# A change to a kernel

A Trainium2 kernel in raw Bass. Each change is traced through the code before it is run; then its result is given, and at the end why.

## The inputs

From the reference program:

~~~python
D_MODEL = 1024
BATCH = 1
SEQ = 512
DEPTH = 1
NSA_HEADS = 16
NSA_KV_GROUPS = 4
NSA_Q_PER_GROUP = NSA_HEADS // NSA_KV_GROUPS
NSA_HEAD_DIM = 64
CMP_BLOCK = 32
CMP_STRIDE = 16
CMP_HIDDEN = 4 * NSA_HEAD_DIM
SEL_BLOCK = 64
SEL_TOPK = 8
WINDOW = 512
Q_BLOCK = 64
SSM_D_INNER = 2 * D_MODEL
SSM_HEAD_DIM = 64
SSM_HEADS = SSM_D_INNER // SSM_HEAD_DIM
SSM_GROUPS = 4
SSM_STATE = 128
SSM_CONV = 4
SSM_CHUNK = 128
FFN_HIDDEN = 2816
FFN_CONV = 3
Q_W = NSA_HEADS * NSA_HEAD_DIM
KV_W = NSA_KV_GROUPS * NSA_HEAD_DIM
NSA_GATE_W = 3 * NSA_HEADS
SSM_BC_W = SSM_GROUPS * SSM_STATE
SSM_XBC_W = SSM_D_INNER + 2 * SSM_BC_W
IN_SIZES = (Q_W, KV_W, KV_W, KV_W, KV_W, KV_W, KV_W, NSA_GATE_W, SSM_D_INNER, SSM_XBC_W, SSM_HEADS, D_MODEL, D_MODEL)
IN_W = Q_W + 6 * KV_W + NSA_GATE_W + SSM_D_INNER + SSM_XBC_W + SSM_HEADS + 2 * D_MODEL
EPS = 1e-6
NEG_INF = -1e30
kernel_name = 'hybrid_nsa_ssd_convglu_block'
~~~

The reference program's inputs, by name, type and shape:

~~~text
x: float32 [1, 512, 1024]
norm1_w: float32 [1, 1024]
w_in: float32 [1, 1024, 9808]
nsa_q_gain: float32 [1, 64]
nsa_k_gain: float32 [1, 3, 64]
cmp_pe_k: float32 [1, 32, 64]
cmp_pe_v: float32 [1, 32, 64]
cmp_wk1: float32 [1, 2048, 256]
cmp_wk2: float32 [1, 256, 64]
cmp_wv1: float32 [1, 2048, 256]
cmp_wv2: float32 [1, 256, 64]
ssm_conv_w: float32 [1, 4, 3072]
ssm_conv_b: float32 [1, 3072]
ssm_dt_bias: float32 [1, 32]
ssm_a_log: float32 [1, 32]
ssm_d: float32 [1, 32]
ssm_norm_w: float32 [1, 2048]
w_proj_a: float32 [1, 1024, 1024]
w_proj_b: float32 [1, 2048, 1024]
w_out: float32 [1, 1024, 1024]
norm2_w: float32 [1, 1024]
ffn_w_up: float32 [1, 1024, 5632]
ffn_conv_w: float32 [1, 3, 5632]
ffn_conv_b: float32 [1, 5632]
ffn_w_down: float32 [1, 2816, 1024]
~~~

## The kernel

This version passes the check below. Parts that the changes do not touch are left out, as marked.

~~~python
from contextlib import ExitStack
import concourse.bass as bass
from concourse import mybir
F32 = mybir.dt.float32
F32R = mybir.dt.float32r
I32 = mybir.dt.int32
ALU = mybir.AluOpType
ACT = mybir.ActivationFunctionType
AX = mybir.AxisListType
ds = bass.ds
P = 128
T = 512
# ... lines 13 to 15 left out
G = 4
# ... lines 17 to 54 left out
    before = [v for v in range(u) if slot_of(v) == slot_of(u)]
# ... lines 56 to 77 left out
def program(nc, io, out, spill):
    with ExitStack() as ctx:
# ... lines 80 to 88 left out
        rstd = sb("rstd", [P, 32])
# ... lines 90 to 170 left out
        zs = sb("zs", [P, NT, T], c=ph1)
# ... lines 172 to 232 left out
        r_hi, r_lo, kcs_hi = sem("r_hi"), sem("r_lo"), sem("kcs_hi")
        tokn_ready, gcopy_ready, vcg_ready = sem("tokn_ready"), sem("gcopy_ready"), sem("vcg_ready")
        v_hi, v_lo, pT_hi, pcT_hi = (sem(n) for n in ("v_hi", "v_lo", "pT_hi_done", "pcT_hi_done"))
        o_half, o_fold, hb_ready, cb_ready = sem("o_half"), sem("o_fold"), sem("hb_ready"), sem("cb_ready")
        c_fill, c_rel, tap_done, xd_ready = sem("c_fill"), sem("c_rel"), sem("tap_done"), sem("xd_ready")
        s_fill, s_rel, c_sub, c_exp, pc_ready = (sem(n) for n in (
            "s_fill", "s_rel", "c_sub", "c_exp", "pc_ready"))
        p_exp, p_ready, pv_done = sem("p_exp"), sem("p_ready"), sem("pv_done")
        y_ready, z_ready, y_turned = sem("y_ready"), sem("z_ready"), sem("y_turned")
        o_stored, z_stored = [sem("o_stored0"), sem("o_stored1")], sem("z_stored")
        conv_done, xc_ready = sem("conv_done"), sem("xc_ready")
        am_ready, seg_fill, seg_exp, m_ready, ymm = (sem(n) for n in (
            "am_ready", "seg_fill", "seg_exp", "m_ready", "ymm"))
        am_lo, adt_split, qk_rooted, pcT_lo = sem("am_lo"), sem("adt_split"), sem("qk_rooted"), sem("pcT_lo")
        xdt_made, sq_summed = sem("xdt_made"), sem("sq_summed")
        xdt_ready, state_ready, yz_ready, ysq_done, yn_rstd, yn_ready = (sem(n) for n in (
            "xdt_ready", "state_ready", "yz_ready", "ysq_done", "yn_rstd", "yn_ready"))
        bar = [sem("phase1_over"), sem("phase2_over")]
        y_loaded = [sem(f"y_loaded{i}") for i in range(6)]
        yT_hi, yT_lo, xr_loaded = sem("yT_hi_done"), sem("yT_lo_done"), sem("xr_loaded")
        mrg_ready, m_hi, m_lo = sem("mrg_ready"), sem("m_hi"), sem("m_lo")
        x1T_fill, h2_hi, h2_lo, rrow_fill, rrow_ready = (sem(n) for n in (
            "x1T_fill", "h2_hi", "h2_lo", "rrow_fill", "rrow_ready"))
        x1_ready, x1_sumsq, x1_rstd, o_ready = (sem(n) for n in ("x1_ready", "x1_sumsq", "x1_rstd", "o_ready"))
        x1_acc, o_acc, out_done = sem("x1_acc"), sem("o_acc"), [sem(f"out_done{i}") for i in range(NT)]
        silu_u, u_conv, a_ready, a_hi, a_lo = (sem(n) for n in (
            "silu_u", "u_conv", "a_ready", "a_hi", "a_lo"))
        TP, TG = 7, 43
        SG = 8 * 3 + 1
        K_BACK, K_CS, K_CMP, K_XZ, K_BT, K_ST, K_YO = 0, 4, 11, 31, 35, 37, 40
        K_UNIT = [5, 8, 13, 16, 19, 22, 25, 28]
# ... lines 264 to 270 stand in the diff
        x1T_banks = (s0, s1, s2, ob)
        xT_banks = (s0, s1, s2, ob, tb[1], gb[1], tb[0], s0)
        def gate_tile(s):
            return chan[:, s, :] if s < 4 else xraw[:, s - 4, :] if s < EARLY_GATES else sg[:, s - EARLY_GATES, :]
        def conv_tile(q):
            return xcx[:, q, :] if q < 4 else xbc[:, q - 4, :]
        def raw_tile(q):
            return xraw[:, q, :] if q < 4 else bcraw[:, q - 4, :]
        def conv_col(g, q):
            return g * 4 + q if q < 4 else g + (16 if q == 4 else 20)
        def x_unit(g, q):
            if q >= 4:
                return U_GRP + GROUP_BLOCKS * g + (OB, OC)[q - 4]
            return X0_UNITS[q] if g == 0 else U_GRP + GROUP_BLOCKS * (g - 1) + OX + q
        def wide(t):
            return t[:, :, :].rearrange("p (a b) n -> p a (b n)", a=2)
        def rows_of(slot):
            cw, fw = io["ssm_conv_w"][0], io["ffn_conv_w"][0]
            return [((CW, cw.rearrange("w (b p) -> (w b) p", p=P), 96),
                     (CB_, io["ssm_conv_b"].rearrange("l (b p) -> (l b) p", p=P), 24)),
                    ((FW01, fw[0:2].rearrange("w (b p) -> (w b) p", p=P), 88),
                     (PEK, io["cmp_pe_k"][0].rearrange("(k a) d -> k (a d)", a=2), 16),
                     (PEV, io["cmp_pe_v"][0].rearrange("(k a) d -> k (a d)", a=2), 16)),
                    ((N1, io["norm1_w"].rearrange("l (b p) -> (l b) p", p=P), 8),
                     (N2, io["norm2_w"].rearrange("l (b p) -> (l b) p", p=P), 8),
                     (SN, io["ssm_norm_w"].rearrange("l (b p) -> (l b) p", p=P), 16),
                     (FW2, fw[2:3].rearrange("w (b p) -> (w b) p", p=P), 44),
                     (FBI, io["ffn_conv_b"].rearrange("l (b p) -> (l b) p", p=P), 44))][slot]
        def q_norm(eng, e, b):
            rs = rstd_qk[:, 8 * b:8 * b + 8]
            eng.tensor_tensor(tokn[e][:, :, :].rearrange("p i (a d) -> p (i a) d", a=2),
# ... lines 302 to 312 left out
        def _(sp):
            def load(u, parts):
                if u >= 2:
                    sp.wait_ge(w_lo, u - 1)
                for dst, src in parts:
                    sp.dma_start(dst, src).then_inc(w_loaded[u % 2], 16)
# ... lines 319 to 326 left out
            for i in range(NT):
                sp.dma_start(xt[:, i, :], x_v[:, i, :]).then_inc(x_loaded[i], 16)
            sides(0, w_in_cols(C_GATE, 48), 48, w_in_cols(C_DT, 80), 80)
            halves(1, w_in_cols(C_KC))
            sp.wait_ge(prow_zero, 1)
            for slot in range(2):
                for r0, src, n in rows_of(slot):
                    sp.dma_start(prow[r0:r0 + n, slot, :], src).then_inc(p_loaded, 16)
            for half in range(2):
                cols = slice(DH * half, DH * (half + 1))
                sp.dma_start(prow[QG:QG + 1, 0, cols], io["nsa_q_gain"]).then_inc(p_loaded, 16)
                sp.dma_start(prow[KG:KG + 3, 0, cols], io["nsa_k_gain"][0]).then_inc(p_loaded, 16)
            for q, name in enumerate(("ssm_dt_bias", "ssm_a_log")):
                sp.dma_start(drow[:, q, :], io[name].broadcast_to((P, SH))).then_inc(p_loaded, 16)
            sp.dma_start(drow[:, 2, :], io["ssm_d"].broadcast_to((P, SH))).then_inc(c_loaded, 16)
            halves(2, w_in_cols(C_KC + P))
            halves(3, w_in_cols(C_KC + 2 * P))
            def compressor(tiles, names):
                for tile, name in zip(tiles, names):
                    sp.dma_start(tile[:, :, :], io[name][0].rearrange("(k p) n -> p k n", p=P)).then_inc(c_loaded, 16)
            compressor(cw1[0:1], ("cmp_wk1",))
            halves(4, w_in_cols(C_KC + 3 * P))
            def qkv(u, g, b):
                if b < 2:
                    return halves(u, w_in_cols(g * 256 + (C_Q + P * b)))
                k, v = ((C_KS, C_VS), (C_KW, C_VW))[b - 2]
                sides(u, w_in_cols(g * DH + k, DH), DH, w_in_cols(g * DH + v, DH), DH)
            def wide_load(u, w, kq, h):
                v = w[2 * P * kq:2 * P * (kq + 1), D // 2 * h:D // 2 * (h + 1)].rearrange("(k p) n -> p k n", p=P)
                load(u, [(wide(wraw[u % 2])[:, kk, :], v[:, kk, :]) for kk in range(2)])
            def heads_rows(u, g, q):
                rows = slice(2 * P * q, 2 * P * (q + 1))
                dst = wide(wraw[u % 2])
                qw = io["w_in"][0, rows, C_Q + 256 * g:C_Q + 256 * (g + 1)]
                kv = io["w_in"][0, rows, C_KS:C_KS + 4 * 256].rearrange("(k p) (s n) -> p k s n", p=P, s=4)
                load(u, [(dst[:, :, 0:256], qw.rearrange("(k p) n -> p k n", p=P))] + [
                    (dst[:, kk, 256:512].rearrange("p (s n) -> p s n", s=4), kv[:, kk, :, DH * g:DH * (g + 1)])
                    for kk in range(2)])
            def z_rows(u, g, q):
                wide_load(u, io["w_in"][0, :, C_Z + 512 * g:C_Z + 512 * (g + 1)], q, 0)
            def x_in(u, g, q):
                halves(u, w_in_cols(g * 512 + (C_X + P * q)))
            def gate_unit(s):
                halves(s + (U_GAT - EARLY_GATES), w_in_cols(s * P + C_GA))
            qkv(5, 0, 0)
            qkv(6, 0, 1)
            compressor(cw1[1:2], ("cmp_wv1",))
            compressor(cw2, ("cmp_wk2", "cmp_wv2"))
            x_in(7, 0, 0)
            qkv(8, 0, 2)
# ... lines 377 to 384 stand in the diff
                                 ystage[32 * a:32 * (a + 1), c, :].rearrange("i (b t) -> i b t", t=32)).then_inc(z_stored, 16)
            for g in range(G):
                u0 = U_GRP + GROUP_BLOCKS * g
                halves(u0 + OB, w_in_cols(g * P + C_B))
                halves(u0 + OC, w_in_cols(g * P + C_C))
                for b in range(4):
                    if g < G - 1:
                        heads_rows(u0 + OQ + b, g + 1, b)
                    else:
# ... lines 394 to 406 stand in the diff
                sp.dma_start(yT[1][:, 4 * i:4 * i + 4, :].bitcast(F32),
                             spill[4 * i:4 * i + 4].rearrange("k p t -> p k t")).then_inc(y_loaded[i], 16)
            sp.wait_ge(bar[0], 2)
# ... lines 410 to 416 stand in the diff
                    y_rows(0)
                y_rows(s - EARLY_GATES - 4)
            for m in range(KD):
                for q in range(3):
                    if m == 0 and q < 2:
                        y_rows(4 + q)
                    w = (io["w_proj_a"], io["w_proj_b"], io["w_proj_b"])[q][0, D * (q // 2):D * (q // 2 + 1), :]
                    halves(m * 3 + (U_MRG + q), w[:, m * P:(m + 1) * P])
            def out_unit(q):
                wide_load(U_OUT + q, io["w_out"][0], q % 4, q // 4)
            out_unit(0)
            out_unit(1)
            out_unit(2)
            sp.wait_ge(bar[1], 2)
            sp.wait_ge(mm_done, U_OUT)
            for i in range(NT):
                sp.dma_start(xres[:, i, :], x_v[:, i, :]).then_inc(xr_loaded, 16)
                if i == 1:
                    out_unit(3)
            for q in range(4, KD):
                out_unit(q)
            for j in range(FB):
                for q in range(2):
                    halves(j * 2 + (U_UP + q), io["ffn_w_up"][0, :, j * P + F * q:j * P + F * q + P])
            out_v = out[0].rearrange("(i p) d -> p i d", p=P)
            def store(n):
                h, i = n // NT, n % NT
                sp.wait_ge(o_ready, n + 1)
                sp.dma_start(out_v[:, i, D // 2 * h:D // 2 * (h + 1)], otile[i][:, :]).then_inc(out_done[i], 16)
            for q in range(FB):
# ... lines 447 to 451 left out
            for half in range(2):
                sp.wait_ge(o_ready, 2 * NT + half)
                c0 = D // 4 * half
                sp.dma_start(out_v[:, NT - 1, D // 2 + c0:D // 2 + c0 + D // 4],
                             otile[NT - 1][:, c0:c0 + D // 4]).then_inc(out_done[NT - 1], 16)
            for i in range(NT):
                sp.wait_ge(out_done[i], 48 if i == NT - 1 else 32)
# ... lines 459 to 517 left out
        def _(pe):
# ... lines 519 to 591 left out
            def start():
                def columns(k, tiles):
# ... lines 594 to 597 left out
                    for i in tiles:
                        last = nc.tensor.transpose(xT_banks[k][:, P * i:P * (i + 1)], xt[:, i, P * k:P * (k + 1)],
                                                   ident[:, :])
                    if 2 in tiles:
# ... lines 602 to 678 left out
            for g in range(G):
# ... lines 680 to 683 left out
                def comp_scores(tiles):
# ... lines 685 to 687 left out
                    if tiles[0]:
                        fill(tau)
                    for i in tiles:
# ... lines 691 to 694 left out
                    if tiles[0]:
# ... lines 696 to 698 left out
                def scores(n):
                    r, br = n // 2, n % 2
                    for q, (bk, tiles) in enumerate(((s0, (3,)), (s1, (2,)), (s2, (1, 0)))):
                        if n:
                            pe.wait_ge(s_rel, g * SG + (3 * (n - 1) + q + 1))
                        for i in tiles:
# ... lines 705 to 829 left out
            def y_transposes(bs):
                pe.wait_ge(yn_ready, G * 4)
                for b in bs:
                    tau = tau_of(G, b)
                    transposes(tau, tau % 2, [(tb[tau % 2][:, P * c:P * (c + 1)], zs[:, c, P * b:P * (b + 1)])
# ... lines 835 to 911 left out
        def _(act):
# ... lines 913 to 936 left out
            def x_scale(i):
                act.wait_ge(x_rstd, 1 + i // 2)
                nc.scalar.activation(xt[:, i, :], xt[:, i, :], ACT.Copy, scale=rstd[:, i:i + 1]).then_inc(xn_ready[i], 1)
# ... lines 940 to 1012 left out
            act.wait_ge(hid_ready, 1)
            act.sem_inc(t_rel, 1)
            evac_x(0, 0)
            t_wait(3)
            nc.scalar.activation(hid[:, :, 0:NW], tb[1][:, :].rearrange("p (q n) -> p q n", q=4)[:, :, 0:NW],
                                 ACT.Copy).then_inc(t_rel, 1)
            t_wait(4)
            nc.scalar.activation(kv_c[:, :, :, :].rearrange("p q g d -> p (q g d)"), tb[0][0:NC, :], ACT.Copy).then_inc(t_rel, 1)
            evac_tokens(8, 0, True)
            evac_tokens(9, 1, True)
            t_wait(5)
            nc.scalar.activation(dec[:, :, :, :].rearrange("p q i h -> p (q i h)"), tb[1][:, 0:384], ACT.Exp).then_inc(t_rel, 1)
            evac_x(0, 1)
            evac_x(0, 2)
            t_wait(6)
            nc.scalar.activation(kcT[:, :, 0:NC], tb[0][:, 0:P].rearrange("p (g c) -> p g c", g=G)[:, :, 0:NC], ACT.Copy,
                                 scale=pcol[:, 0, KG:KG + 1]).then_inc(t_rel, 1)
            act.wait_ge(t_rel, TP)
            nc.scalar.activation(kcs[:, 0, :, :], kcT[:, :, :], ACT.Copy).then_inc(kcs_hi, 1)
            act.wait_ge(t_fill, TP)
            act.sem_inc(o_stored[0], 16)
            act.sem_inc(o_stored[1], 16)
            def comp_bias(g):
                for r in range(R):
                    nc.scalar.activation(cbias[:, :, r, :], negdist_c[:, :, :], ACT.Copy,
                                         scale=slopes[:, g * R + r:g * R + r + 1]).then_inc(cb_ready, 1)
            def spill_to(kt, src, stored):
                act.dma_start(spill[ds(kt, 1)].rearrange("a p t -> p (a t)"), src).then_inc(stored, 16)
            def y_square(g, c):
                act.wait_ge(yz_ready, g * 4 + (c + 1))
# ... lines 1043 to 1051 stand in the diff
                    tau = tau_of(G, b)
                    t_wait(tau)
                    nc.scalar.activation(ystage[:, b, :], tb[tau % 2][:, :], ACT.Copy,
                                         scale=pcol[:, 2, ds((G - 1) * 4 + (SN + b), 1)]).then_inc(y_ready, 1)
                    act.wait_ge(y_ready, b + 1)
                    act.sem_inc(t_rel, 1)
                    spill_to((G - 1) * 4 + (8 + b), ystage[:, b, :], z_stored)
            def head_bias(g, r):
                nc.scalar.activation(hbias[r % 2][:, :], negdist[:, :], ACT.Copy,
                                     scale=slopes[:, g * R + r:g * R + r + 1]).then_inc(hb_ready, 1)
            def value_high(br):
                nc.scalar.activation(vst[:, br, :, 0, :], tokq[:, 2 + br, :, DH:P], ACT.Copy).then_inc(v_hi, 1)
            for g in range(G):
                u0 = U_GRP + GROUP_BLOCKS * g
                def T_(k):
                    tau = tau_of(g, k)
                    return tau, tau % 2
                ROUND_END = {0: (3,), 2: (4, 5), 3: (6,), 4: (7,), 6: (8, 9), 7: (10,)}
                def evac_gate(u, dst):
                    act.wait_ge(mm_done, u + 1)
                    nc.scalar.activation(dst, gb[u % 2][:, :], ACT.Copy).then_inc(g_rel, 1)
                    hi(u + 3)
                def evac_heads(i):
                    u = u0 + OQ + i
                    act.wait_ge(mm_done, u + 1)
                    src = gb[u % 2][:, :].rearrange("p (b n) -> p b n", b=4)
                    nc.scalar.activation(tokq[:, :, i, :], src, ACT.Copy)
                    nc.scalar.activation(sq[:, :, i, :], src[:, 0:2, :], ACT.Square)
                    nc.scalar.activation(sq_k[:, :, i, :], src[:, 2:4, 0:DH], ACT.Square).then_inc(g_rel, 1)
                def evac_z(c):
# ... lines 1082 to 1088 stand in the diff
                        evac_z(2 * (n // 2 - 2) + i)
                    elif g < G - 1:
                        if n == 1 and i == 0:
                            act.wait_ge(v_lo, g * 2 + 2)
                        evac_heads(2 * (n // 2) + i)
                def evac_block(n):
                    if n == 0:
                        act.wait_ge(v_lo, g * 2 + 2)
                    u = u0 + OQ + n
                    act.wait_ge(mm_done, u + 1)
                    nc.scalar.activation(gate_tile(n), gb[u % 2][:, :], ACT.Copy).then_inc(g_rel, 1)
                def evac_late(q):
                    if g < G - 1:
                        evac_x(g + 1, q)
                    else:
                        act.wait_ge(conv_done, G * 6)
                        evac_gate(u0 + OX + q, gate_tile(4 + q))
                def heads_high(e, g=g):
                    gain = HEADS[e][1]
                    tau = tau_of(g, K_BACK + e)
                    par = tau % 2
                    t_wait(tau)
                    if e in (1, 2):
                        nc.scalar.activation(khh[e - 1][:, :], tb[par][:, :], ACT.Copy,
                                             scale=pcol[:, 0, gain:gain + 1]).then_inc(r_hi, 1)
                    else:
                        r = 0 if e == 0 else 2
                        for rows in (slice(0, DH), slice(DH, P)):
                            nc.scalar.activation(qs[r + rows.start // DH][rows, :], tb[par][rows, :], ACT.Copy,
                                                 scale=pcol[rows, 0, gain:gain + 1]).then_inc(r_hi, 1)
# ... lines 1119 to 1129 left out
                evac_x(g, 4)
                if g == 0:
                    value_high(0)
                    value_high(1)
                    comp_bias(0)
                    head_bias(0, 1)
                def out_half(r):
                    act.wait_ge(pv_done, g * 8 + (2 * r + 2))
                    if r % 2 == 0:
                        act.wait_ge(o_stored[r // 2], g * 16 + 16)
                    to, fr = DH * (r % 2), DH * (1 - r % 2)
                    nc.scalar.activation(obuf[r // 2][to:to + DH, :], ob[fr:fr + DH, :], ACT.Copy).then_inc(o_half, 1)
                def o_out(pair):
                    act.wait_ge(o_fold, g * R + (2 * pair + 2))
                    spill_to(g * 2 + pair, obuf[pair][:, :], o_stored[pair])
                def exps(n, tiles=(3, 2, 1, 0)):
                    for i in tiles:
                        act.wait_ge(s_rel, g * SG + (3 * n + {3: 0, 2: 1, 1: 2, 0: 2}[i] + 1))
                        o, w = off[i], P * (i + 1)
                        nc.scalar.activation(prob[n % 2][:, o:o + w], sneg[n % 2][:, o:o + w], ACT.Exp, scale=-1.0,
                                             bias=negmx[n % 2][:, i:i + 1],
                                             accum_out=rsum[n % 2][:, i:i + 1]).then_inc(p_exp, 1)
                def am_low(k):
                    if k == 0:
                        act.wait_ge(adt_split, 1)
                    if k >= 2:
                        act.wait_ge(seg_fill, g * 8 + (k - 1))
                    for h in range(4):
                        e = g * SE + 4 * (k % 2) + h
                        ins_ = nc.scalar.activation(amask_lo[k % 2][:, h, :], tri_le[:, :], ACT.Copy,
# ... lines 1160 to 1167 stand in the diff
                        act.wait_ge(conv_done, g * 6 + 4)
                        nc.scalar.activation(xcx[:, :, :], xcx[:, :, :], ACT.Silu).then_inc(xc_ready, 1)
                    if n in (2, 4, 6):
                        out_half(n // 2 - 1)
                    if n == 5:
                        o_out(0)
                    if n % 2 == 0 and 0 < n < 6:
                        head_bias(g, n // 2 + 1)
                    for j in range(3):
                        tau, par = T_(K_UNIT[n] + j)
                        w = piece_w[j]
                        t_wait(tau)
                        if n > 0 and j == 0:
                            act.wait_ge(pv_done, g * 8 + n)
                        nc.scalar.activation(pT[0][:, offT[j]:offT[j] + w], tb[par][:, 0:w], ACT.Copy).then_inc(pT_hi, 1)
                        if 0 < n < 7 and j == 1:
                            exps(n + 1, (3, 2))
                        if n == 0 and j == 1:
                            evac_x(g, 5)
                        if n % 2 and j == (2 if n % 4 == 1 else 1):
                            evac_tile(n, 0)
                        if n == 0 and j == 2:
                            act.wait_ge(c_sub, g + 1)
                            nc.scalar.activation(cs3, cs3, ACT.Exp).then_inc(c_exp, 1)
                    if n == 1:
                        for q in range(2):
                            tau, par = T_(K_CMP + q)
                            t_wait(tau)
                            for half in range(2):
                                rows = slice(DH * half, DH * (half + 1))
                                nc.scalar.activation(pcT[half][rows, 256 * q:256 * (q + 1)], tb[par][rows, 0:256],
                                                     ACT.Copy).then_inc(pcT_hi, 1)
                    if n == 0:
                        exps(1)
                    elif n < 7:
                        exps(n + 1, (1, 0))
                    if n < 6:
                        first_tap(g, CONVS[n])
                    if n < 4 and g == G - 1:
                        evac_block(n)
                    elif n % 2:
                        evac_tile(n, 1)
                    for q in ROUND_END.get(n, ()):
# ... lines 1211 to 1216 stand in the diff
                act.wait_ge(conv_done, g * 6 + 6)
                nc.scalar.activation(xbc[:, :, :], xbc[:, :, :], ACT.Silu).then_inc(xc_ready, 1)
                if g < G - 1:
                    act.wait_ge(sq_summed, g + 2)
                for c in range(NT):
                    tau, par = T_(K_XZ + c)
                    t_wait(tau)
                    if c == 2:
                        t_wait(tau_of(g, K_XZ + 3))
                    nc.scalar.activation(xd[c], tb[par][:, :], ACT.Copy).then_inc(t_rel, 1)
                am_low(0)
                evac_late(0)
                o_out(1)
                act.wait_ge(t_rel, tau_of(g, K_BT))
                for q in range(2):
                    tau, par = T_(K_BT + q)
                    t_wait(tau)
                    nc.scalar.activation(Bt[:, 2 * q:2 * q + 2, :].rearrange("p c n -> p (c n)"), tb[par][:, 0:256],
                                         ACT.Copy).then_inc(t_rel, 1)
                def seg_e(k):
                    act.wait_ge(seg_fill, g * 8 + (k + 1))
                    if k >= 2:
                        act.wait_ge(ymm, g * 8 + (k - 1))
                    nc.scalar.activation(Ldec[k % 2][:, :, :].rearrange("p h n -> p (h n)"), (s1, s2)[k % 2][:, :],
                                         ACT.Exp).then_inc(seg_exp, 1)
                am_low(1)
                seg_e(0)
                if g:
                    act.wait_ge(z_stored, 256 * g)
                for c in range(3):
                    if c == 1:
                        seg_e(1)
                    tau, par = T_(K_ST + c)
                    t_wait(tau)
                    dst = state[:, 0, :] if c == 0 else stc[:, c - 1, :]
                    nc.scalar.activation(dst, tb[par][:, :], ACT.Copy).then_inc(t_rel, 1)
                am_low(2)
                am_low(3)
                evac_late(1)
                for k in range(8):
                    if k < 6:
                        seg_e(k + 2)
                    if k < 4:
                        am_low(k + 4)
                    if k < 2 and g < G - 1:
                        head_bias(g + 1, k)
                        value_high(k)
                    if k == 7 and g < G - 1:
                        heads_high(0, g + 1)
                    if k >= 3 and k % 2 == 1:
                        y_square(g, (k - 3) // 2)
                    if k == 5:
# ... lines 1269 to 1275 stand in the diff
                evac_gate(U_GAT + b, gate_tile(EARLY_GATES + b))
            act.drain().then_inc(bar[0], 1)
            act.wait_ge(bar[0], 2)
            act.wait_ge(mm_done, U_GAT + 2)
            act.wait_ge(g_rel, B_GAT + 2)
            for s in range(EARLY_GATES + 2, GATE_BLOCKS):
                u = U_GAT - EARLY_GATES + s
                act.wait_ge(mm_done, u + 1)
                nc.scalar.activation(gate_tile(s), gb[u % 2][:, :], ACT.Sigmoid).then_inc(g_rel, 1)
                hi(u + 3)
                early = {2: chan[:, :, :], 4: sg[:, 0:2, :]}
                if s - EARLY_GATES in early:
                    part = early[s - EARLY_GATES]
                    nc.scalar.activation(part, part, ACT.Sigmoid).then_inc(gates_ready, 1)
                if s < EARLY_GATES + 8:
                    i = s - EARLY_GATES - 2
                    act.wait_ge(y_loaded[i], 16)
                    if 2 <= i < 5:
                        for k in range(4 * i, 4 * i + 4):
                            ins_ = nc.scalar.activation(yT[0][:, k, :], yT[1][:, k, :].bitcast(F32), ACT.Copy,
                                                        scale=pcol[:, 2, SN - 8 + k:SN - 7 + k])
                    else:
                        ins_ = nc.scalar.activation(yT[0][:, 4 * i:4 * i + 4, :], yT[1][:, 4 * i:4 * i + 4, :].bitcast(F32),
                                                    ACT.Copy)
                    ins_.then_inc(yT_hi, 1)
            for m2 in range(KD // 2):
                for j in range(2):
                    m = m2 * 2 + j
                    u = U_MRG + 3 * m
                    act.wait_ge(mm_done, u + 1)
# ... lines 1306 to 1369 left out
        def _(dve):
# ... lines 1371 to 1406 left out
            for pair in range(2):
                cols = slice(2 * pair, 2 * pair + 2)
                dve.wait_ge(sumsq, 2 * pair + 2)
                rsqrt(rstd[:, cols], stat[:, cols], 2, 1.0 / D, last=x_rstd)
                dve.wait_ge(x_rstd, pair + 1)
                i = 3 * pair
                V.tensor_scalar(xt[:, i, :], xt[:, i, :], rstd[:, i:i + 1], None, ALU.mult).then_inc(xn_ready[i], 1)
# ... lines 1414 to 1500 left out
            rsqrt(rstd[0:NC, 0:G], stat[0:NC, :], G, 1.0 / DH)
            for a in range(2):
                ins = V.tensor_tensor(kdup[:, :, a, :], kv_c[:, 0, :, :],
                                      rstd[0:NC, 0:G].unsqueeze(2).broadcast_to((NC, G, DH)), ALU.mult)
# ... lines 1505 to 1514 left out
            seq.fence()
            qk_root(0)
            q_norm(V, 0, 0)
            k_norm(V, 1, 2)
            k_norm(V, 2, 3)
            q_norm(V, 3, 1)
            lo(13)
            dve.wait_ge(t_fill, TP)
            dve.wait_ge(const_ready, CONSTS)
            dve.wait_ge(c_loaded, 80)
            seq.done(V.memset(cs[:, :, :, :], 0.0))
            for tile in vcg:
                seq.done(V.tensor_scalar(tile[:, :, :, :].rearrange("p r a d -> p (r a d)"), negdist[:, :], 0.0, None, ALU.mult))
            seq.fence()
            def key_consts(g):
                V.tensor_copy(kcg[:, :, :], kcs[:, :, g:g + 1, :].rearrange("p h a c -> p h (a c)")).then_inc(gcopy_ready, 1)
            def value_consts(g):
                for r in range(R):
                    seq.done(V.tensor_copy(vcg[g % 2][32 * r:32 * r + NC, r, :, :], vc_all[:, g, :, :].bitcast(F32)))
                    low = 32 * ((r + 2) % R)
                    ins_ = V.tensor_copy(vcg[g % 2][low:low + NC, r, 0, :], vc_all[:, g, 0, :].bitcast(F32))
                    if r < R - 1:
                        seq.done(ins_)
                ins_.then_inc(vcg_ready, 1)
            value_consts(0)
            dve.wait_ge(kcs_hi, 1)
            seq.done(V.tensor_tensor(kcs[:, 1, :, :], kcT[:, :, :], kcs[:, 0, :, :].bitcast(F32), ALU.subtract))
            dve.sem_inc(r_lo, 2)
            seq.fence()
            key_consts(0)
# ... lines 1545 to 1553 stand in the diff
                                ALU.subtract).then_inc(v_lo, 1)
            for g in range(G):
                u0 = U_GRP + GROUP_BLOCKS * g
                def T_(k):
                    return tau_of(g, k)
                def rel(k):
                    dve.wait_ge(t_rel, T_(k) + 1)
                gcols = gates[:, :, ds(g * 12, 12)].rearrange("p i (r b) -> p i r b", b=3)
                cs3 = cs[:, :, :, :].rearrange("p i r c -> p (i r) c")[:, :, 0:NC]
                def q_lo(e, r, g=g):
                    dve.wait_ge(r_hi, g * 6 + (2 if e == 0 else 6))
                    bank_ = tb[tau_of(g, K_BACK + e) % 2]
                    for rows, other in ((slice(0, DH), slice(DH, P)), (slice(DH, P), slice(0, DH))):
                        t_ = qs[r + rows.start // DH]
                        V.scalar_tensor_tensor(t_[other, :], bank_[rows, :], pcol[rows, 0, QG:QG + 1],
                                               t_[rows, :].bitcast(F32), ALU.mult, ALU.subtract).then_inc(r_lo, 1)
                    dve.wait_ge(r_lo, g * 6 + (4 if e == 0 else 8))
                    dve.sem_inc(t_rel, 1)
                def k_lo(e, g=g):
                    dve.wait_ge(r_hi, g * 6 + (e + 2))
                    gain = HEADS[e][1]
                    V.scalar_tensor_tensor(kll[e - 1][:, :], tb[tau_of(g, K_BACK + e) % 2][:, :], pcol[:, 0, gain:gain + 1],
                                           khh[e - 1][:, :].bitcast(F32), ALU.mult, ALU.subtract).then_inc(r_lo, 1)
                    dve.wait_ge(r_lo, g * 6 + (e + 4))
                    dve.sem_inc(t_rel, 1)
                if g == 0:
                    q_lo(0, 0)
                    k_lo(1)
                lo(u0 + 1)
                k_lo(2)
                q_lo(3, 2)
                def ttr(n):
                    r = n // 2
                    dve.wait_ge(hb_ready, g * R + r + 1)
                    for q, (bk, tiles) in enumerate(((s0, (3,)), (s1, (2,)), (s2, (1, 0)))):
                        dve.wait_ge(s_fill, g * SG + (3 * n + q + 1))
                        for i in tiles:
                            o, w = 256 if i == 0 else 0, P * (i + 1)
                            ins_ = V.tensor_tensor_reduce(sneg[n % 2][:, off[i]:off[i] + w], bk[:, o:o + w],
                                                          hbias[r % 2][:, P * (3 - i):T], -1.0, 3e38, ALU.add, ALU.min,
# ... lines 1594 to 1601 stand in the diff
                for half in range(2):
                    if half:
                        dve.wait_ge(t_fill, T_(K_CS) + 1)
                    part = (ob, tb[T_(K_CS) % 2])[half][:, :].rearrange("p (n a c) -> p n a c", a=2, c=32)
                    rows = slice(8 * half, 8 * half + 8)
                    seq.done(V.tensor_tensor(cs3[:, rows, :], part[:, :, 0, 0:NC], cb3[:, rows, :], ALU.add))
                    seq.fence()
                    V.tensor_tensor(cs3[:, rows, :], part[:, :, 1, 0:NC], cs3[:, rows, :],
                                    ALU.add).then_inc((c_rel, t_rel)[half], 1)
                lo(u0 + 2)
                lo(u0 + 3)
                def comp_exponents():
                    dve.wait_ge(c_rel, g + 1)
                    rel(K_CS)
                    seq.done(V.tensor_reduce(cstat[:, 0, :], cs3, AX.X, ALU.max))
                    seq.fence()
                    V.tensor_tensor(cs3, cs3, cstat[:, 0, :].unsqueeze(2).broadcast_to((P, NT * R, NC)),
                                    ALU.subtract).then_inc(c_sub, 1)
                def comp_probs():
                    dve.wait_ge(c_exp, g + 1)
                    seq.done(V.tensor_reduce(cstat[:, 0, :], cs3, AX.X, ALU.add))
                    seq.fence()
                    seq.done(V.reciprocal(cstat[:, 1, :], cstat[:, 0, :]))
                    seq.fence()
                    seq.done(V.tensor_tensor(cstat[:, 2, :].rearrange("p (i r) -> p i r", i=NT),
                                             cstat[:, 1, :].rearrange("p (i r) -> p i r", i=NT),
                                             anyvis[:, :].unsqueeze(2).broadcast_to((P, NT, R)), ALU.mult))
                    seq.fence()
                    seq.done(V.tensor_tensor(cstat[:, 0, :].rearrange("p (i r) -> p i r", i=NT),
                                             cstat[:, 2, :].rearrange("p (i r) -> p i r", i=NT), gcols[:, :, :, 0], ALU.mult))
                    seq.fence()
                    V.tensor_tensor(cs3, cs3, cstat[:, 0, :].unsqueeze(2).broadcast_to((P, NT * R, NC)),
                                    ALU.mult).then_inc(pc_ready, 1)
                def scale(n):
                    r, br = n // 2, n % 2
                    dve.wait_ge(p_exp, g * 32 + (4 * n + 4))
                    seq.done(V.reciprocal(pscale[n % 2][:, :], rsum[n % 2][:, :]))
                    seq.fence()
                    seq.done(V.tensor_tensor(pscale[n % 2][:, :], pscale[n % 2][:, :], gcols[:, :, r, 1 + br], ALU.mult))
                    seq.fence()
                    for i in range(NT):
                        pr = prob[n % 2][:, off[i]:off[i] + P * (i + 1)]
                        ins_ = V.tensor_scalar(pr, pr, pscale[n % 2][:, i:i + 1], None, ALU.mult)
# ... lines 1645 to 1659 stand in the diff
                                        pT[0][:, offT[j]:offT[j] + w].bitcast(F32), ALU.subtract).then_inc(t_rel, 1)
                def cmp_low():
                    for q in range(2):
                        dve.wait_ge(pcT_hi, g * 4 + (2 * q + 2))
                        cols = slice(256 * q, 256 * (q + 1))
                        for half in range(2):
                            rows, other = (slice(DH * h, DH * (h + 1)) for h in (half, 1 - half))
                            V.tensor_tensor(pcT[half][other, cols], tb[T_(K_CMP + q) % 2][rows, 0:256],
                                            pcT[half][rows, cols].bitcast(F32), ALU.subtract).then_inc(pcT_lo, 1)
                        dve.wait_ge(pcT_lo, g * 4 + (2 * q + 2))
                        dve.sem_inc(t_rel, 1)
                def out_fold(r):
                    dve.wait_ge(o_half, g * R + (r + 1))
                    half = slice(DH * (r % 2), DH * (r % 2) + DH)
                    V.tensor_tensor(obuf[r // 2][half, :], ob[half, :], obuf[r // 2][half, :], ALU.add).then_inc(o_fold, 1)
                def bc(ap, n=SE, w=DH):
                    return ap.unsqueeze(2).broadcast_to((P, n, w))
                def heads(ap):
                    return ap.rearrange("p (e d) -> p e d", e=SE)
                for n in range(8):
                    scale(n)
                    if n in (1, 5):
                        lo(u0 + 4 + n)
                    if n < 7:
                        ttr(n + 1)
                    if n in (2, 4, 6):
                        out_fold(n // 2 - 1)
                    if n == 0:
                        value_low(g, 0)
                        value_low(g, 1)
# ... lines 1690 to 1728 left out
                def combine(c):
# ... lines 1730 to 1736 left out
                    V.tensor_tensor(zs[:, c, :], xd[c], zs[:, c, :], ALU.mult).then_inc(yz_ready, 1)
# ... lines 1738 to 1752 left out
                for k in range(6):
# ... lines 1754 to 1756 left out
                    if k < 3:
                        rel(K_ST + k)
                        if k == 0:
                            V.tensor_copy(rstd[:, 0:1], state[:, 0, 0:1]).then_inc(state_ready, 1)
# ... lines 1761 to 1780 left out
            y_root(G - 1)
# ... lines 1782 to 1859 left out
            rsqrt(rstd[:, 0:NT], stat[:, :], NT, 1.0 / D)
            V.tensor_copy(rcol[:, :, :], rstd[:, 0:NT].unsqueeze(2).broadcast_to((P, NT, P))).then_inc(x1_rstd, 1)
# ... lines 1862 to 1931 left out
    spill = nc.dram_tensor("spill", (24, P, T), F32, kind="Internal").ap()
# ... lines 1933 to 1935 left out
~~~

## The check

Each version is built for the chip and then run in the instruction-level simulator with its race detector on. The run must end, and the outputs must be finite and agree with the reference within bounds. A version can fail by a data race, a semaphore race, a deadlock, NaN or inf, wrong values, a read of memory that it has not written, or a refusal by the build. The simulator fills memory that was never written with NaN and refuses most reads of bytes that still belong to an earlier tile. The race detector takes semaphore waits and drains, with what follows from them, as order. Queue order serves between TensorE's matmuls and transposes, except in the row-tile case below; on another engine it does not order a compute instruction's write after an earlier compute instruction's read, whatever the distance. It also counts as data races, when nothing orders them, two engines on one PSUM bank and 32-partition quadrant, reads included; two matmuls from different row tiles of one tiling mode into one bank and quadrant; and two Pool instructions in which different Q7 cores both read or both write the same 16 partitions, the cores being counted from each operand's start partition. A wait on an engine's compute instruction covers its earlier compute instructions. Most reads of SBUF or PSUM bytes last written under another tensor's name are refused, padding included.

## Change 1, to the kernel above

~~~diff
--- before.py
+++ after.py
@@ -264,7 +264,9 @@
         PIECES = ((0,), (1,), (2, 3))
         def tau_of(g, k):
             return TP + g * TG + k
-        TURNS = {1: 2, 2: 3, 3: 0, 4: 1}
+        Y_ROOT = 1
+        Y_TILES = {1: (0, 1), 2: (2,), 3: (3,)}
+        TURNS = {2: 0, 3: 1, 4: 2, 5: 3}
         HEADS = ((0, QG), (2, KG + 1), (3, KG + 2), (1, QG))
         CONVS = (0, 1, 2, 3, 4, 5)
         tok_banks = [(s0, s1, s2, ob), (gb[B_UP % 2], gb[(B_UP + 1) % 2], tb[0], tb[1])]
@@ -377,8 +379,8 @@
             qkv(9, 0, 3)
             for q in range(1, 4):
                 x_in(9 + q, 0, q)
-            def y_out(gy, n, c):
-                sp.wait_ge(y_turned, gy * 4 + n)
+            def y_out(gy, c):
+                sp.wait_ge(y_turned, gy * 4 + c + 1)
                 rows = spill[8 + 4 * gy:12 + 4 * gy].rearrange("k p t -> (k p) t").rearrange("(b i) t -> i b t", i=32)
                 for a in range(4):
                     sp.dma_start(rows[:, :, P * c + 32 * a:P * c + 32 * (a + 1)],
@@ -394,13 +396,15 @@
                         halves(u0 + OQ + b, w_in_cols(b * P + C_GA))
                 for b in range(4):
                     z_rows(u0 + OZ + b, g, b)
-                    if g and b + 1 in TURNS:
-                        y_out(g - 1, b + 1, TURNS[b + 1])
+                    if g and b >= 2:
+                        y_out(g - 1, b - 2)
                 for q in range(4):
                     if g < G - 1:
                         x_in(u0 + OX + q, g + 1, q)
                     else:
                         halves(u0 + OX + q, w_in_cols((4 + q) * P + C_GA))
+                    if g and q < 2:
+                        y_out(g - 1, 2 + q)
             for s in range(EARLY_GATES, EARLY_GATES + 5):
                 gate_unit(s)
             def y_rows(i):
@@ -410,7 +414,7 @@
             sp.wait_ge(mm_done, U_GAT + 2)
             for i in range(2):
                 sp.wait_ge(o_stored[i], 16 * (G + 1))
-            sp.wait_ge(z_stored, 256 * (G - 1) + 64)
+            sp.wait_ge(z_stored, 64 * (G + 1))
             for s in range(EARLY_GATES + 5, GATE_BLOCKS):
                 gate_unit(s)
                 if s == EARLY_GATES + 5:
@@ -1043,9 +1047,9 @@
                 if c:
                     act.wait_ge(ysq_done, g * 4 + c)
                 nc.scalar.activation(junk[:, :], zs[:, c, :], ACT.Square, accum_out=stat[:, c:c + 1]).then_inc(ysq_done, 1)
-            def y_scale(g):
-                act.wait_ge(yn_rstd, g + 1)
-                for c in range(2):
+            def y_scale(gy, tiles):
+                act.wait_ge(yn_rstd, gy + 1)
+                for c in tiles:
                     nc.scalar.activation(zs[:, c, :], zs[:, c, :], ACT.Copy, scale=rstd[:, c:c + 1]).then_inc(yn_ready, 1)
             def y_back_out():
                 for b in range(4):
@@ -1082,7 +1086,7 @@
                     u = u0 + OZ + c
                     act.wait_ge(mm_done, u + 1)
                     if g:
-                        act.wait_ge(y_turned, g * 4)
+                        act.wait_ge(y_turned, (g - 1) * 4 + c + 1)
                     nc.scalar.activation(zs[:, c, :], gb[u % 2][:, :], ACT.Copy).then_inc(g_rel, 1)
                 def evac_tile(n, i):
                     if n >= 4:
@@ -1160,8 +1164,6 @@
                                                     scale=adtr[:, 1, k // 2, e:e + 1].bitcast(F32))
                     ins_.then_inc(am_lo, 1)
                 exps(0)
-                if g:
-                    y_scale(g - 1)
                 cs3 = cs[:, :, :, :].rearrange("p i r c -> p (i r) c")[:, :, 0:NC]
                 for n in range(8):
                     if n == 7:
@@ -1211,6 +1213,8 @@
                         hi(u0 + OQ + q)
                     if n == 2 and g < G - 1:
                         comp_bias(g + 1)
+                    if g and n in Y_TILES:
+                        y_scale(g - 1, Y_TILES[n])
                 act.wait_ge(g_rel, u0 + OX)
                 nc.scalar.activation(zs[:, :, :], zs[:, :, :], ACT.Silu).then_inc(z_ready, 1)
                 out_half(3)
@@ -1269,7 +1273,7 @@
                         evac_late(2)
             y_square(G - 1, 3)
             evac_late(3)
-            y_scale(G - 1)
+            y_scale(G - 1, (0, 1))
             act.wait_ge(z_stored, 256 * (G - 1))
             y_back_out()
             for b in range(2):
@@ -1545,9 +1549,10 @@
             def y_root(gy):
                 dve.wait_ge(ysq_done, gy * 4 + 4)
                 rsqrt(rstd[:, 0:NT], stat[:, :], NT, 1.0 / 512, last=yn_rstd)
-                dve.wait_ge(yn_rstd, gy + 1)
-                for c in (2, 3):
-                    V.tensor_scalar(zs[:, c, :], zs[:, c, :], rstd[:, c:c + 1], None, ALU.mult).then_inc(yn_ready, 1)
+                if gy == G - 1:
+                    dve.wait_ge(yn_rstd, gy + 1)
+                    for c in (2, 3):
+                        V.tensor_scalar(zs[:, c, :], zs[:, c, :], rstd[:, c:c + 1], None, ALU.mult).then_inc(yn_ready, 1)
             def value_low(g, br):
                 dve.wait_ge(v_hi, g * 2 + (br + 1))
                 V.tensor_tensor(vst[:, br, :, 1, :], tokq[:, 2 + br, :, DH:P], vst[:, br, :, 0, :].bitcast(F32),
@@ -1594,8 +1599,6 @@
                                                           negmx[n % 2][:, i:i + 1])
                         ins_.then_inc(s_rel, 1)
                 ttr(0)
-                if g:
-                    y_root(g - 1)
                 dve.wait_ge(c_fill, g + 1)
                 dve.wait_ge(cb_ready, g * R + R)
                 cb3 = cbias[:, :, :, :].rearrange("p i r c -> p (i r) c")
@@ -1645,15 +1648,15 @@
                         if i < NT - 1:
                             seq.done(ins_)
                     ins_.then_inc(p_ready, 1)
-                def y_turn(n):
-                    c = TURNS[n]
-                    if n == 1:
-                        dve.wait_ge(yn_ready, g * 4)
+                def y_turn(c):
+                    dve.wait_ge(yn_ready, (g - 1) * 4 + c + 1)
                     V.transpose(ystage[:, c, :], zs[:, c, :]).then_inc(y_turned, 1)
                 def p_low(n, js=range(3)):
                     for j in js:
-                        if g and n in TURNS and j == 2:
-                            y_turn(n)
+                        if g and j == 2 and n == Y_ROOT:
+                            y_root(g - 1)
+                        if g and j == 2 and n in TURNS:
+                            y_turn(TURNS[n])
                         dve.wait_ge(pT_hi, g * 24 + (3 * n + j + 1))
                         w = piece_w[j]
                         V.tensor_tensor(pT[1][:, offT[j]:offT[j] + w], tb[T_(K_UNIT[n] + j) % 2][:, 0:w],
~~~

### Trace

1. Hunks in order.
 - `TURNS` moves to rounds 2..5. `Y_ROOT` and `Y_TILES` are new.
 - `y_out(gy, c)` waits `y_turned` at `gy*4+c+1` and reads `ystage`.
 - The SP calls of `y_out` move: tiles 0, 1 after z loads 2, 3, and tiles 2, 3 after x loads 0, 1.
 - SP's wait on `z_stored` before phase 2 goes from `256*(G-1)+64` to `64*(G+1)`.
 - `y_scale(gy, tiles)` takes a tile list (`zs`, `rstd`, `yn_ready`).
 - `evac_z` waits per tile on `y_turned`.
 - The early `y_scale(g-1)` is removed and put at the ends of rounds 1, 2, 3. The last group scales (0, 1).
 - `y_root` runs the DVE scaling only for `gy == G-1`. It leaves the spot after `ttr(0)` for `p_low`.
 - `y_turn(c)` waits `yn_ready` per tile.

2. `yn_ready` counts. For gy=0, Act scales tiles 0, 1 at the end of round 1, 2 at the end of round 2 and 3 at the end of round 3, giving 1..4 in tile order. `y_turn(c)` at g=1 waits `0+c+1`, which means exactly that tile. For gy=3, Act adds two and DVE adds two, so the total is 12+4=16, and `pe.wait_ge(yn_ready, G * 4)` asks for 16. The two engines mix only there, and the only wait asks for the full total. This closes.

3. Can the new order deadlock between Act and DVE? Act at the end of round 1 waits `yn_rstd`. DVE issues `y_root` in `p_low(1)` before its wait for piece 2. Its predecessor waits concern `pT_hi` pieces 0, 1 and `ttr(2)`. Act has already passed `exps(2, (1, 0))`, which needs all of `ttr(2)`, and has given piece 2. `y_turn(0)` in round 2 needs Act's end of round 1. `y_turn(2)` in round 4 needs the end of round 2, and `y_turn(3)` in round 5 the end of round 3. No cycle on the printed lines; the calls of `p_low` are left out.

4. Is `zs` overwritten too early? `evac_z(c)` runs for n=5 (c=0, 1) and n=7 (c=2, 3). At g=1 it waits `y_turned` for 1, 2, 3, 4. DVE turns tiles 0..3 in rounds 2..5 in that order, each `V.transpose(...).then_inc(y_turned, 1)`. At g=3 the first wait is 2*4+1=9, tile 0 of gy=2. The read of each tile is thus finished before the write.

5. Does dropping DVE's own `dve.wait_ge(yn_rstd, gy + 1)` expose `rstd` or `stat`? Act's scaling waits `yn_rstd`, so its read of `rstd` is ordered. The next printed DVE write of `rstd`, `V.tensor_copy(rstd[:, 0:1], state...)`, follows `y_turn(3)`, whose `yn_ready` wait covers the Act scalings. Act's later `y_square` into `stat` follows its own wait on `yn_rstd`. The body of `rsqrt` and its scratch are left out; `y_turn(0)` gives transitive completion one round later.

6. Does SP stall a weight load that a producer of `y_turned` needs? Act's `ROUND_END` raises offset 7 (z load 3) at n=4. That load is behind `y_out(g-1,0)`, which needs the round-2 turn. Offset 8 (x load 0) is raised at n=6, behind `y_out(1)`, which needs round 3. Offset 9 is raised at n=6, behind `y_out(2)`, round 4. Offset 10 is raised at n=7, behind `y_out(3)`, round 5. Every turn comes before the round that needs the load, so there is no cycle.

7. Does a new turn overwrite `ystage` while the old store reads it? In group g, Act waits `z_stored` at `256 * g` before the state evacuations. That is all four tiles of `gy=g-1`, since each `y_out` has four DMAs of 16: 64 per tile, 256 per group. DVE's `rel(K_ST + k)` follows Act's `t_rel`, so the turns of group g+1 come after the stores. Closed.

8. The new SP wait. Totals of `z_stored`: gy=0, 1, 2 give 3*256=768. `y_back_out` adds four `spill_to(..., z_stored)` of 16 each, 64 in all. The end value is 832. The old line asked for 256*3+64=832. The new line asks for 64*5=320. Could the count have changed with the rewrite of `y_out`? The `for a in range(4)` loop with `.then_inc(z_stored, 16)` is still there, so 832 stands. The value 320 is passed already in group 2.

9. Does something else order the last four stores? For gy=3 Act writes `spill[(G - 1) * 4 + (8 + b)]`, rows 20..23. SP reads `spill[4 * i:4 * i + 4]` in `y_rows(i)`, so i=5 reads rows 20..23. Between them stands `act.wait_ge(z_stored, 256 * (G - 1))`, before the stores, so it covers the first 768 only. Then come `act.drain().then_inc(bar[0], 1)` and `sp.wait_ge(bar[0], 2)`. Does the drain cover them? They run on the SDMA engines, and Act only issues them. The Trainium skill's DMA page says that the full completion semaphore is what shows that the data landed, and that DMAs on the same engines are not ordered among themselves. `o_stored` at 16*(G+1) counts other DMAs, to rows 0..7. `mm_done` and the `w_lo` waits in `load` say nothing of these stores. `y_rows` itself issues its DMA with no wait of its own.

10. The earlier rows 8..19 are safe: Act passed 768 before its drain and SP follows through `bar[0]`. Of the rows of `spill`, only 20..23 are open: four DRAM writes issued by Act against the SP read of `y_rows(5)`, at `m == 0`, q=1. Is it a semaphore race instead? At SP's wait the count is already known to be at least 768 through Act and the barrier, so the wait at 320 is met trivially and adds no ambiguity. The other operands keep their shapes, and no space is added.

11. Weighing. The moved root, scaling and turning close by their per-tile counts. The open item is the wait at 320 in place of 832, which leaves the DRAM write and read of rows 20..23 unordered on every schedule. A detector that goes by order reports it even if the bytes land in time. The forecast is a data race on `spill`, met at the load of the last y rows.

Verdict before the run: it fails with a data race (chance of passing: 4 in 100).

### Result

The version failed with a data race.

~~~text
RaceCondition: Single-core race (core 0)
READ(spill) without proper synchronization with prior op WRITE(spill) that updates z_stored to 784, but this READ only waited on z_stored >= 768. Both are SDMA packets (numbered per (queue, engine) ring, over the whole run, in the order their producers registered them): prior is packets on HWDGE queue of Activation (qActDynamicHW) engines 0,1,2,3,4,5,6,7,8,9,10,11,12,13,14,15 (#13 on engine 0); current is packets on HWDGE queue of SP (qSPDynamicHW) engines 0,1,2,3,4,5,6,7,8,9,10,11,12,13,14,15 (#241 on engine 0): different DMA queues, and nothing but a waited semaphore orders packets across qu [cut]
Prior Instruction I-9405 : ACT DMACopy out=[dt.float32@spill_set+1310720:[[512, 128], [1, 512]]] in=[dt.float32@piece_e_set+1024:[[3584, 128], [1, 512]]] queue=qActDynamicHW mode=Copy oob_is_err=True cce_op=AluOpType.bypass single_packet=False ant_dge_precooked=True  update:S[z_stored]+=16
Current Instruction I-387 :  SP DMACopy out=[dt.float32@yT_lo_set+10240:[[12288, 128], [512, 4], [1, 512]]] in=[dt.float32@spill_set+1310720:[[512, 128], [65536, 4], [1, 512]]] queue=qSPDynamicHW mode=Copy oob_is_err=True cce_op=AluOpType.bypass single_packet=False ant_dge_precooked=True  update:S[y_loaded5]+=16
~~~

## Trying a fix

Steps 8 to 10 found it. Offset 1310720 is 20 * 65536, row 20: the first Act store (`z_stored` to 784) against `y_rows(5)`, ordered only by the 768 that Act waited for. The message's queue detail is cut. SP must wait for all 832.

~~~diff
--- before.py
+++ after.py
@@ -415,5 +415,5 @@
             for i in range(2):
                 sp.wait_ge(o_stored[i], 16 * (G + 1))
-            sp.wait_ge(z_stored, 64 * (G + 1))
+            sp.wait_ge(z_stored, 256 * (G - 1) + 64)
             for s in range(EARLY_GATES + 5, GATE_BLOCKS):
                 gate_unit(s)
~~~

The wait at 832 needs every increment of `z_stored`: 768 from `y_out` and 64 from `y_back_out`. All are issued before Act's drain and SP's own wait, so it can be met, and no increment can stand in for another. It orders rows 20..23 before `y_rows(5)`. The moved root, scaling and turns keep their new places. The remaining risk is a second fault later in the run, or one resting on left-out lines such as the body of `rsqrt`. Chance of passing: 93 in 100.

The patched version passed the check.

The run confirms that waiting for all 832 closes the race, and the check reports no second fault; the patched version was not run on a chip. The patch cures the fault, because the read of the last rows needs the full 832. The wait stands where it stood before the change, so the gate loads after it and `y_rows(0)` to `y_rows(4)` also wait for the last stores, although they read none of rows 20..23. The moved root, scaling and turns stay; only the lowered threshold is given up. On the printed lines, a wait for 832 directly before `y_rows(5)` would order that read as well; this was not run, and left-out lines may rest on the earlier wait.

## Why change 1 failed

The deciding rule is in the Trainium skill's DMA page: only the full completion count shows that a DMA's data has landed, so a dependent DMA has to be issued after a wait for it. Before the change, SP's own wait for the full total protected the last rows. A chip is exposed to stale rows too, though a given run might land them in time.

The trace in hindsight. The forecast was right, for the real cause. Steps 8 to 10 decided it, and their counts hold when recounted. The run also bore out step 9 on the barrier: Act's earlier wait reached SP through it, while the drain did not cover the stores.

Step 3 rested partly on the left-out calls of `p_low`, step 5 on the left-out body of `rsqrt`. The patched version keeps the moved root, scaling and turns, so the check accepts them.

To carry over. When a change rewrites the threshold of a semaphore that DMAs raise, add up the increments of every transfer that the dependent access needs, and every other increment that could be counted in their place. A wait below that total does not show that the data has landed, unless other waits order the rest. For DMAs that Act issues, a drain of Act does not replace the missing part.
